# Expert pair loop: activation transpose moved to other PSUM banks and later in the turn, normalised input stored block-major, late ring places re-chosen

A Trainium2 kernel in raw Bass, reviewed for correctness before it was run.

## The reference

~~~python
import math
import jax, jax.numpy as jnp
from jax import lax
import numpy as np
D_MODEL = 1024
BATCH = 1
SEQ = 256
DEPTH = 1
RET_HEADS = 8
RET_HEAD_DIM = 128
RET_WIDTH = RET_HEADS * RET_HEAD_DIM
RET_CHUNK = 128
ROPE_BASE = 10000.0
GN_EPS = 1e-5
POOL_WINDOWS = (2, 4, 8, 16)
POOL_GROUPS = len(POOL_WINDOWS)
POOL_WIDTH = D_MODEL
POOL_GROUP = POOL_WIDTH // POOL_GROUPS
N_BRANCHES = 2
IN_WIDTH = 4 * RET_WIDTH + POOL_WIDTH + N_BRANCHES * D_MODEL
N_EXPERTS = 32
TOP_K = 4
D_FF = D_MODEL
SWIGLU_ALPHA = 1.702
SWIGLU_LIMIT = 7.0
EXPERT_BLOCK = 128
PLE_DIM = 256
RMS_EPS = 1e-6
kernel_name = "hybrid_retention_pool_moe_block"
def rms_norm(x, g):
    xf = x.astype(jnp.float32)
    y = xf * lax.rsqrt(jnp.mean(xf * xf, axis=-1, keepdims=True) + RMS_EPS)
    return (y * g.astype(jnp.float32)).astype(x.dtype)
def rotary(x, positions):
    half = x.shape[-1] // 2
    inv = ROPE_BASE ** (-jnp.arange(half, dtype=jnp.float32) / half)
    ang = positions.astype(jnp.float32)[..., None] * inv
    cos = jnp.cos(ang)[:, :, None, :]
    sin = jnp.sin(ang)[:, :, None, :]
    xf = x.astype(jnp.float32)
    x1, x2 = xf[..., :half], xf[..., half:]
    return jnp.concatenate([x1 * cos - x2 * sin, x2 * cos + x1 * sin], axis=-1)
def retention_chunkwise(q, k, v):
    B, S, H, Dh = q.shape
    N = S // RET_CHUNK
    log_gamma = jnp.log1p(-jnp.exp2(-5.0 - jnp.arange(H, dtype=jnp.float32)))
    qc = q.reshape(B, N, RET_CHUNK, H, Dh)
    kc = k.reshape(B, N, RET_CHUNK, H, Dh)
    vc = v.reshape(B, N, RET_CHUNK, H, Dh)
    idx = jnp.arange(RET_CHUNK, dtype=jnp.float32)
    diff = idx[:, None] - idx[None, :]
    causal = diff >= 0
    dmat = jnp.where(causal[None], jnp.exp(log_gamma[:, None, None] * jnp.where(causal, diff, 0.0)[None]), 0.0)
    scores = jnp.einsum('bnihd,bnjhd->bnhij', qc, kc) * dmat
    inner = jnp.einsum('bnhij,bnjhe->bnihe', scores, vc)
    zeta = jnp.exp(log_gamma[:, None] * (RET_CHUNK - 1.0 - idx)[None])
    kv = jnp.einsum('bnjhd,hj,bnjhe->nbhde', kc, zeta, vc)
    chunk_decay = jnp.exp(log_gamma * RET_CHUNK)[None, :, None, None]
    def step(state, kv_n):
        return state * chunk_decay + kv_n, state
    _, prev = lax.scan(step, jnp.zeros((B, H, Dh, Dh), q.dtype), kv)
    xi = jnp.exp(log_gamma[:, None] * (idx + 1.0)[None])
    cross = jnp.einsum('bnihd,nbhde,hi->bnihe', qc, prev, xi)
    return (inner + cross).reshape(B, S, H, Dh)
def pool_mixer(u, w_pool, pool_scale):
    B, S, C = u.shape
    uf = u.astype(jnp.float32)
    csum = jnp.cumsum(uf, axis=1)
    pos = jnp.arange(S)
    outs = []
    for gi, w in enumerate(POOL_WINDOWS):
        sl = slice(gi * POOL_GROUP, (gi + 1) * POOL_GROUP)
        c = csum[..., sl]
        lagged = jnp.pad(c, ((0, 0), (w, 0), (0, 0)))[:, :S]
        count = jnp.minimum(pos + 1, w).astype(jnp.float32)[None, :, None]
        mixed = ((c - lagged) / count - uf[..., sl]).astype(u.dtype)
        outs.append(jnp.einsum('bsc,cd->bsd', mixed, w_pool[gi]))
    return jnp.concatenate(outs, axis=-1) * pool_scale
def swiglu_clamped(gu):
    gate, up = gu[..., :D_FF], gu[..., D_FF:]
    gate = jnp.minimum(gate, SWIGLU_LIMIT)
    up = jnp.clip(up, -SWIGLU_LIMIT, SWIGLU_LIMIT)
    return (up + 1.0) * (gate * jax.nn.sigmoid(gate * SWIGLU_ALPHA))
def moe(h, w_router, b_router, w_gate_up, b_gate_up, w_down, b_down):
    B, S, D = h.shape
    T = B * S
    A = T * TOP_K
    xt = h.reshape(T, D)
    logits = (xt @ w_router + b_router).astype(jnp.float32)
    top_val, top_idx = lax.top_k(logits, TOP_K)
    top_w = jax.nn.softmax(top_val, axis=-1)
    flat_e = top_idx.reshape(A)
    flat_tok = (jnp.arange(A, dtype=jnp.int32) // TOP_K)
    flat_w = top_w.reshape(A)
    order = jnp.argsort(flat_e)
    sorted_e = flat_e[order]
    counts = jnp.bincount(flat_e, length=N_EXPERTS)
    padded = (counts + EXPERT_BLOCK - 1) // EXPERT_BLOCK * EXPERT_BLOCK
    starts = jnp.cumsum(counts) - counts
    pends = jnp.cumsum(padded)
    pstarts = pends - padded
    rank = jnp.arange(A, dtype=jnp.int32) - starts[sorted_e]
    dest = pstarts[sorted_e] + rank
    n_blocks = (A + EXPERT_BLOCK - 1) // EXPERT_BLOCK + N_EXPERTS
    P = n_blocks * EXPERT_BLOCK
    slot_tok = jnp.full((P,), T, jnp.int32).at[dest].set(flat_tok[order])
    slot_w = jnp.zeros((P,), jnp.float32).at[dest].set(flat_w[order])
    block_e = jnp.clip(jnp.searchsorted(pends, jnp.arange(n_blocks) * EXPERT_BLOCK, side='right'), 0, N_EXPERTS - 1)
    x_pad = jnp.concatenate([xt, jnp.zeros((1, D), xt.dtype)], axis=0)
    xb = x_pad[slot_tok].reshape(n_blocks, EXPERT_BLOCK, D)
    def expert_block(args):
        xblk, e = args
        act = swiglu_clamped(xblk @ w_gate_up[e] + b_gate_up[e])
        return act @ w_down[e] + b_down[e]
    yb = lax.map(expert_block, (xb, block_e)).reshape(P, D)
    yb = yb * slot_w[:, None].astype(yb.dtype)
    y = jnp.zeros((T + 1, D), yb.dtype).at[slot_tok].add(yb)[:T]
    return y.reshape(B, S, D)
def setup_inputs(seed: int = 0) -> dict:
    key = jax.random.key(seed)
    ks = jax.random.split(key, 24)
    f32 = jnp.float32
    nrm = lambda k, shape, scale: jax.random.normal(k, shape, f32) * scale
    L = DEPTH
    return {
        "x": nrm(ks[0], (BATCH, SEQ, D_MODEL), 1.0),
        "p": nrm(ks[1], (DEPTH, BATCH, SEQ, PLE_DIM), 1.0),
        "positions": jnp.broadcast_to(jnp.arange(SEQ, dtype=jnp.int32)[None], (BATCH, SEQ)),
        "g_mix_norm": 1.0 + nrm(ks[2], (L, D_MODEL), 0.05),
        "w_in": nrm(ks[3], (L, D_MODEL, IN_WIDTH), D_MODEL ** -0.5),
        "g_ret_norm": 1.0 + nrm(ks[4], (L, RET_WIDTH), 0.05),
        "w_pool": nrm(ks[5], (L, POOL_GROUPS, POOL_GROUP, POOL_GROUP), POOL_GROUP ** -0.5),
        "pool_scale": 1.0 + nrm(ks[6], (L, POOL_WIDTH), 0.05),
        "w_branch": nrm(ks[7], (L, N_BRANCHES, RET_WIDTH, D_MODEL), RET_WIDTH ** -0.5),
        "w_out": nrm(ks[8], (L, D_MODEL, D_MODEL), D_MODEL ** -0.5),
        "g_ffn_norm": 1.0 + nrm(ks[9], (L, D_MODEL), 0.05),
        "w_router": nrm(ks[10], (L, D_MODEL, N_EXPERTS), D_MODEL ** -0.5),
        "b_router": nrm(ks[11], (L, N_EXPERTS), 0.01),
        "w_gate_up": nrm(ks[12], (L, N_EXPERTS, D_MODEL, 2 * D_FF), D_MODEL ** -0.5),
        "b_gate_up": nrm(ks[13], (L, N_EXPERTS, 2 * D_FF), 0.01),
        "w_down": nrm(ks[14], (L, N_EXPERTS, D_FF, D_MODEL), D_FF ** -0.5),
        "b_down": nrm(ks[15], (L, N_EXPERTS, D_MODEL), 0.01),
        "g_ple_norm": 1.0 + nrm(ks[16], (L, D_MODEL), 0.05),
        "w_ple_gate": nrm(ks[17], (L, D_MODEL, D_MODEL), D_MODEL ** -0.5),
        "w_ple_proj": nrm(ks[18], (L, PLE_DIM, D_MODEL), PLE_DIM ** -0.5),
        "g_final": 1.0 + nrm(ks[19], (D_MODEL,), 0.05),
    }
def reference(x, p, positions, g_mix_norm, w_in, g_ret_norm, w_pool, pool_scale, w_branch, w_out,
              g_ffn_norm, w_router, b_router, w_gate_up, b_gate_up, w_down, b_down,
              g_ple_norm, w_ple_gate, w_ple_proj, g_final):
    B, S, D = x.shape
    for i in range(DEPTH):
        h = rms_norm(x, g_mix_norm[i])
        proj = h @ w_in[i]
        q, k, v, g_ret, u_pool, gate_a, gate_b = jnp.split(
            proj, np.cumsum([RET_WIDTH] * 4 + [POOL_WIDTH, D_MODEL]).tolist(), axis=-1)
        qh = rotary(q.reshape(B, S, RET_HEADS, RET_HEAD_DIM), positions)
        kh = rotary(k.reshape(B, S, RET_HEADS, RET_HEAD_DIM), positions) * (RET_HEAD_DIM ** -0.5)
        vh = v.reshape(B, S, RET_HEADS, RET_HEAD_DIM).astype(jnp.float32)
        ret = retention_chunkwise(qh, kh, vh)
        mu = jnp.mean(ret, axis=-1, keepdims=True)
        var = jnp.mean(jnp.square(ret - mu), axis=-1, keepdims=True)
        ret = ((ret - mu) * lax.rsqrt(var + GN_EPS)).reshape(B, S, RET_WIDTH)
        ret = (ret * g_ret_norm[i].astype(jnp.float32)).astype(x.dtype)
        y_ret = jax.nn.silu(g_ret) * ret
        y_pool = pool_mixer(u_pool, w_pool[i], pool_scale[i])
        branch_a = y_ret @ w_branch[i, 0]
        branch_b = y_pool @ w_branch[i, 1]
        merged = jax.nn.sigmoid(gate_a) * branch_a + jax.nn.sigmoid(gate_b) * branch_b
        x = x + merged @ w_out[i]
        h2 = rms_norm(x, g_ffn_norm[i])
        x = x + moe(h2, w_router[i], b_router[i], w_gate_up[i], b_gate_up[i], w_down[i], b_down[i])
        h3 = rms_norm(x, g_ple_norm[i])
        ple_gate = jax.nn.sigmoid(h3 @ w_ple_gate[i])
        x = x + ple_gate * (p[i].astype(x.dtype) @ w_ple_proj[i])
    return rms_norm(x, g_final)
_drawn_inputs = setup_inputs
def setup_inputs(seed=0):
    import zlib
    import numpy as np
    out = dict(_drawn_inputs(seed))
    spreads = {}
    factors = {'b_gate_up': 8.0, 'b_down': 8.0, 'g_ple_norm': 7.371}
    for name, (base, spread) in spreads.items():
        noise = np.random.default_rng([zlib.crc32(name.encode()), seed]).standard_normal(out[name].shape)
        drawn = base * np.exp(spread * noise) if base else spread * noise
        out[name] = __import__('jax').numpy.asarray(drawn.astype(out[name].dtype))
    for name, factor in factors.items():
        out[name] = (out[name] * factor).astype(out[name].dtype)
    return out
~~~

## The kernel before

This version passed the check below.

Parts that the change does not touch are left out, as marked.

~~~python
from contextlib import ExitStack
import concourse.bass as bass
from concourse import mybir
F32 = mybir.dt.float32
F32R = mybir.dt.float32r
I32 = mybir.dt.int32
ALU = mybir.AluOpType
ACT = mybir.ActivationFunctionType
AX = mybir.AxisListType
P = 128
SEQ, D = 256, 1024
TILES = SEQ // P
KD = D // P
HEADS = 8
N_EXPERTS, TOP_K = 32, 4
WINDOWS = (2, 4, 8, 16)
BLOCK = 64
BLOCKS_MAX = SEQ // BLOCK
RMS_EPS, GN_EPS = 1e-6, 1e-5
LIMIT, ALPHA = 7.0, 1.702
BIG = 3.0e38
TWO_PI_HI, TWO_PI_MID = 6.28125, 0.0019350051879882812
TWO_PI_LO = 6.283185307179586 - TWO_PI_HI - TWO_PI_MID
ROUND = 12582912.0
SLOTS, SLOT = 20, 2048
N = 512
COLUMN_BLOCKS = [0, 1, 2, 3, 4, 5, 8, 9, 6, 7, 10, 11, 12, 13]
POOL_AFTER = 12
MIXER_SLOTS = 6
POOL_CHUNK = 2 * POOL_AFTER
BRANCH, OUT = len(COLUMN_BLOCKS), len(COLUMN_BLOCKS) + 4
MIXER_BLOCKS = OUT + 2
MIXER_CHUNKS = 2 * MIXER_BLOCKS + 1
PARTS = 4
PIECE = 2 * N
PIECES = 6
PAIRS = N_EXPERTS // 2
UNITS = 2
UP_ROWS, DOWN_ROWS = UNITS, 2 * UNITS
UPS, DOWNS = 2 * KD // UNITS, KD // UNITS
PER_TURN = UPS + DOWNS
PLACES = SLOTS // UNITS
FINE = 2 * KD
MIXER_BUFFERS = (8, 7, 2, 4, 6, 3, 5, "hT")
FINE_UNITS = (12, 13, 14, 15, 0, 1, 2, 3, 8, 9, 10, 11, 4, 5, 6, 7)
LATE_PLACES = (8, 9) if UNITS == 2 else (4,)
BIGS = (PAIRS - 1) * PER_TURN + DOWNS
ALL_USED = FINE + BIGS
ROUTE_TURN, BIAS_TURN, EMBED_TURN = 11, 12, 13
PLE_BLOCK = MIXER_BLOCKS
PROJ_UNIT, P_UNIT = 18, 19
PLE_RAW = (4, 5, 16, 17)
LAST_DOWN = (0, 1, 2, 3, 12, 13, 14, 15)
MORE_PLACES = PLACES - 1
class Ring:
    def __init__(self):
        free = [(0, at) for at in LATE_PLACES]
        free += [(f + UNITS, FINE_UNITS[f] // UNITS) for f in range(0, FINE, UNITS)]
        self.place, self.free_at, self.nth = [], [], []
        had = [0] * PLACES
        self.retired = None
        for g in range(BIGS):
            if self.retired is None and g >= (EMBED_TURN - 2) * PER_TURN and free[0][1] == PLACES - 1:
                self.retired = (g, free.pop(0)[0])
            last = g >= BIGS - DOWNS
            taken = next(i for i, (_, at) in enumerate(free) if not last or UNITS * at in LAST_DOWN)
            value, at = free.pop(taken)
            had[at] += 1
            self.place.append(at)
            self.free_at.append(value)
            self.nth.append(had[at])
            if not last:
                free.append((FINE + g + 1, at))
        self.had = had
        self.raw_free = [max(value for value, at in free + [(self.retired[1], PLACES - 1)] if at == unit // UNITS)
                         for unit in PLE_RAW]
RING = Ring()
def chunk_of(piece):
# ... lines 79 to 82 left out
IDENT, INVF = 0, P
EARLY = INVF + 64
TRI = EARLY
ONES = TRI + P
IOTA = ONES + P
EYE = IOTA + BLOCKS_MAX * BLOCK + BLOCK
DMAT = EYE + N_EXPERTS
ZETA = DMAT + HEADS * P
XI = ZETA + HEADS
POOLM = XI + HEADS
N_CONST = POOLM + 3 * len(WINDOWS) * P
G_MIX, G_RET, G_POOL, G_FFN, G_PLE, G_HG = (KD * i for i in range(6))
class ExpertSemaphores:
    def __init__(self, sem, tag):
        self.onehot_ready = sem(tag + "_onehot_ready")
        self.gathered = sem(tag + "_gathered")
        self.hg_ready = sem(tag + "_hg_ready")
        self.sel_ready = sem(tag + "_sel_ready")
        self.gate_ready = sem(tag + "_gate_ready")
        self.up_read = sem(tag + "_up_read")
        self.sig_ready = sem(tag + "_sig_ready")
        self.act_ready = sem(tag + "_act_ready")
        self.act_xposed = sem(tag + "_act_xposed")
        self.actT_ready = sem(tag + "_actT_ready")
        self.os_ready = sem(tag + "_os_ready")
        self.sw_ready = sem(tag + "_sw_ready")
# ... lines 109 to 120 left out
def build(nc, t):
    ctx = ExitStack()
    with ctx:
        def sem(name):
            return ctx.enter_context(nc.semaphore(name))
        def sb(name, shape, over=None, before=0):
            views = []
            if over:
                with ExitStack() as freed:
                    if before:
                        freed.enter_context(nc.sbuf_tensor(name + "_before", [P, before], F32))
                    for n, part in over:
                        views.append(freed.enter_context(nc.sbuf_tensor(n, part, F32R)))
            return [ctx.enter_context(nc.sbuf_tensor(name, shape, F32))] + views
# ... lines 135 to 140 left out
        B = {i: sb(f"B{i}", [P, 2048])[0] for i in (0, 1)}
# ... lines 142 to 148 left out
        bias_split = ctx.enter_context(nc.sbuf_tensor("bias_split", [P, 2 * D], F32R))
        sel = ctx.enter_context(nc.sbuf_tensor("sel", [P, P], F32R))
# ... lines 151 to 155 left out
        ps = ctx.enter_context(nc.psum_tensor("ps", [P, 8, N], F32))
# ... lines 157 to 191 left out
        EP = N_EXPERTS + 2
# ... lines 193 to 270 left out
        SUM_BANKS = (4, 5, 6, 7)
# ... lines 272 to 339 left out
        left_body = {n: sem(f"left_body_{n}") for n in ("sp", "pe", "act", "dve")}
        def more_pairs(name, eng, body, skipped, before=None):
            top_count = eng.value_load(count_top[0:1, 0:1], min_val=0, max_val=SEQ)
            with eng.If(top_count > BLOCK):
# ... lines 344 to 358 left out
        def _(sp):
# ... lines 360 to 370 left out
            for i, g in enumerate((t["g_mix_norm"], t["g_ret_norm"], t["pool_scale"], t["g_ffn_norm"], t["g_ple_norm"])):
                sp.dma_start(vec_rows[KD * i:KD * (i + 1), :], g[0].rearrange("(k p) -> k p", p=P)).then_inc(vec_loaded, 16)
            sp.dma_start(hg_rows, t["g_ffn_norm"][0].rearrange("(m q) -> m q", q=UP_ROWS * P)).then_inc(vec_loaded, 16)
            sp.dma_start(pos_int, t["positions"][0].rearrange("(i p) -> i p", p=P)).then_inc(vec_loaded, 16)
            w_in = t["w_in"][0].rearrange("(k p) n -> p k n", p=P)
# ... lines 376 to 394 left out
            def load_fine(unit):
# ... lines 396 to 398 left out
                w = t["w_gate_up"][0, e, UP_ROWS * P * m:UP_ROWS * P * (m + 1), :].rearrange("(p j) n -> p j n", j=UP_ROWS)
                sp.dma_start(ring[:, unit, :], w[:, c % UP_ROWS, :]).then_inc(fine_loaded[unit], 16)
            def load_up(at, m, e):
                w = t["w_gate_up"][0, bass.ds(e, 1), UP_ROWS * P * m:UP_ROWS * P * (m + 1), :]
                sp.dma_start(place(at), w.rearrange("e (p j) n -> p (e j n)", j=UP_ROWS)).then_inc(loaded[at], 16)
            def load_down(at, m, e):
                w = t["w_down"][0, bass.ds(e, 1), DOWN_ROWS * P * m:DOWN_ROWS * P * (m + 1), :]
# ... lines 406 to 474 left out
            for n in range(2):
                for half in range(2):
                    at = 2 * n + half
                    sp.wait_ge(used, RING.raw_free[at])
                    sp.dma_start(ring[:, PLE_RAW[at], :].rearrange("p (k n) -> p k n", k=4),
                                 w_gate[:, 4 * half:4 * half + 4, n * N:(n + 1) * N]).then_inc(gate_loaded[at], 16)
            for i in range(TILES):
                sp.wait_ge(scaled, i + 1)
# ... lines 483 to 486 left out
        def _(pe):
            def mm(out, lhsT, rhs, start, stop):
                return pe.matmul(out, lhsT, rhs, start=start, stop=stop, skip_group_check=True)
            def transpose_bank(src, bank, j, done):
                for kk in range(2):
                    for i in range(TILES):
# ... lines 493 to 495 left out
                last.then_inc(done, 1)
            def transpose16(src, done, free=None):
                for j in range(KD // 2):
                    if free:
                        semaphore, value, per_bank = free
                        pe.wait_ge(semaphore, value + per_bank * j)
                    transpose_bank(src, 4 + j, j, done)
            def products(piece, part, i, parts, n_bank):
# ... lines 504 to 511 left out
                return last
            def project(block, parts, n_bank, ready=None):
                for part in range(PARTS):
                    if ready:
# ... lines 516 to 630 left out
            transpose16(ret, yrT_psum, free=(ypT_ready, 2, 2))
            def merged_to_width(half):
                pe.wait_ge(branch_read, 2 * half + 2)
                for j in (2 * half, 2 * half + 1):
                    transpose_bank(merged, 4 + j, j, mT_psum)
            for unit in range(4):
# ... lines 637 to 644 left out
                if unit == 2:
                    merged_to_width(0)
            def finish_by_tile(half, n):
                pieces = [(2 * half + which, PARTS * OUT + 6 + which) for which in range(2)]
                for part, piece in pieces:
# ... lines 650 to 655 left out
            for turn in range(4):
                half, n = turn // 2, turn % 2
                if turn == 3:
                    finish_by_tile(half, n)
                    continue
                for which in range(2):
                    part, piece = 2 * half + which, PARTS * OUT + 2 * turn + which
                    pe.wait_ge(mT_ready, part + 1)
                    pe.wait_ge(lo_ready, piece + 1)
# ... lines 665 to 681 left out
            for c in range(KD):
                if c < 4:
                    pe.wait_ge(hT_first, c + 1)
                if c >= 4 and c % 2 == 0:
                    pe.wait_ge(hT_ready, KD + c // 2 - 1)
                last = mm(ps[0:N_EXPERTS, 0, 0:SEQ], w_router[:, c, :], hT[:, c, :], c == 0, c == KD - 1)
# ... lines 688 to 693 left out
            up_bias(first, 0, range(0, 3))
            pe.wait_ge(mask_ready, 1)
            mm(ps[:, 4, 0:2 * N_EXPERTS], tri, mask_flat, True, False)
            mm(ps[:, 4, N_EXPERTS:2 * N_EXPERTS], ones, mask[:, 0, :], False, True).then_inc(route_psum, 1)
            up_bias(first, 0, range(3, 4))
            def gather(s, pair):
                pe.wait_ge(s.onehot_ready, pair + 1)
                for b in range(2):
                    for c in range(KD // 2):
                        for i in range(TILES):
                            k = 4 * b + c
                            last = mm(ps[:, 6 + b, c * P:(c + 1) * P],
                                      xn[:, i, UP_ROWS * P * (k // UP_ROWS) + k % UP_ROWS:UP_ROWS * P * (k // UP_ROWS + 1):UP_ROWS],
                                      onehot[:, i, :], i == 0, i == TILES - 1)
                    last.then_inc(s.gathered, 1)
            def both(s, pair, weights, lhsT, c, width, bank, frees):
                for n in range(width // N):
                    for h in range(2):
                        last = mm(ps[h * BLOCK:(h + 1) * BLOCK, bank + n, :], lhsT[:, c, h * BLOCK:(h + 1) * BLOCK],
                                  weights(s, pair, h, c)[:, n * N:(n + 1) * N], width == D and c == 0, c == KD - 1)
                        if frees and n == width // N - 1:
                            last.then_inc(s.chunk_used, 1)
            def gate_up(s, pair):
                per = 1 if is_fine(s, pair) else UP_ROWS
                for c in range(KD):
                    if c % 4 == 0:
                        pe.wait_ge(s.hg_ready, 2 * pair + 1 + c // 4)
                    for h in range(2):
                        up_ready(pe, s, pair, h, c)
                    both(s, pair, up_weights, hg, c, 2 * D, 0, c % per == per - 1)
            def act_to_width(s, pair):
                for half in range(2):
                    pe.wait_ge(s.act_ready, 2 * pair + (half + 1 if DOWN_ROWS == 4 else 2))
                    for j in range(4):
                        c = 4 * half + j
                        start = DOWN_ROWS * P * (c // DOWN_ROWS)
                        last = pe.transpose(ps[:, 6 + half, j * P:(j + 1) * P],
                                            gate[:, start + c % DOWN_ROWS:start + DOWN_ROWS * P:DOWN_ROWS], ident)
                    last.then_inc(s.act_xposed, 1)
            def down(s, pair, bank=4):
                for c in range(KD):
                    if c % 4 == 0:
                        pe.wait_ge(s.actT_ready, 2 * pair + 1 + c // 4)
                    for h in range(2):
                        down_ready(pe, s, pair, h, c)
                    both(s, pair, down_weights, actT, c, D, bank, c % DOWN_ROWS == DOWN_ROWS - 1)
            def scatter_weights(s, pair):
                pe.wait_ge(s.sw_ready, pair + 1)
                for i in range(TILES):
                    last = pe.transpose(ps[:, 3, i * P:(i + 1) * P], weighted[:, i, :], ident)
                last.then_inc(s.swt_done, 1)
            def scatter(s, pair, actT_read=None):
                pe.wait_ge(s.st_ready, pair + 1)
                pe.wait_ge(s.os_ready, pair + 1)
                for i in range(4):
                    n, tile = i // 2, i % 2
                    if actT_read is not None and n:
                        pe.wait_ge(s.actT_ready, actT_read + i - 2)
                    mm(ps[:, SUM_BANKS[i], :], scatterT[:, tile * P:(tile + 1) * P],
                       slot_rows[:, n * N:(n + 1) * N], True, True).then_inc(s.scattered, 1)
            def project_ple(turn):
                pe.wait_ge(first.up_read, turn + 1)
                pe.wait_ge(p_loaded, 16)
                pe.wait_ge(proj_loaded, 16)
                for c in range(2):
                    for i in range(TILES):
                        last = pe.transpose(ps[:, 3, c * SEQ + i * P:c * SEQ + (i + 1) * P],
                                            p_in[:, i, c * P:(c + 1) * P], ident)
                last.then_inc(pT_psum, 1)
                pe.wait_ge(pT_ready, 1)
# ... lines 764 to 770 left out
            def route_rest(turn):
                pe.wait_ge(comb_ready, 1)
                pe.wait_ge(first.up_read, turn + 1)
                for i in range(TILES):
                    pe.transpose(ps[0:N_EXPERTS, 3, i * P:(i + 1) * P], comb[:, i, 0:N_EXPERTS], ident)
                for i in range(TILES):
                    last = mm(ps[0:1, 3, SEQ:SEQ + N_EXPERTS], ones[:, 0:1], mask[:, i, :], i == 0, i == TILES - 1)
                last.then_inc(route_psum, 1)
                pe.wait_ge(route_ready, 1)
            def output_bias(turn):
                pe.wait_ge(late_loaded, 32)
                pe.wait_ge(route_ready, 1)
                pe.wait_ge(first.up_read, turn + 1)
                for i in range(4):
                    n, tile = i // 2, i % 2
                    mm(ps[:, i, :], combT[:, tile * P:(tile + 1) * P], b_down[:, n * N:(n + 1) * N],
                       True, True).then_inc(bias_psum, 1)
                pe.wait_ge(bias_read, 4)
            def pair_turn(turn, is_first=False, is_last=False):
                if not is_first:
                    pe.wait_ge(first.up_read, turn)
                    scatter_weights(first, turn - 2)
                pe.wait_ge(first.hg_ready, 2 * turn + 2)
                act_to_width(first, turn - 1)
                pe.wait_ge(first.up_read, turn)
                up_bias(first, turn, range(0, 3))
                if not is_first:
                    pe.wait_ge(first.st_ready, turn - 1)
                up_bias(first, turn, range(3, 4))
                if not is_first:
                    scatter(first, turn - 2, 2 * turn - 1)
                gate_up(first, turn)
                if is_first:
                    pe.wait_ge(first.actT_ready, 2 * turn)
                else:
                    pe.wait_ge(first.acc_done, 4 * turn - 4)
                if not is_last:
                    gather(first, turn + 1)
                down(first, turn - 1)
            pe.wait_ge(xn_ready, TILES)
            gather(first, 0)
            gate_up(first, 0)
            gather(first, 1)
            pair_turn(1, is_first=True)
            for turn in range(2, PAIRS):
                pair_turn(turn, is_last=turn == PAIRS - 1)
                if turn == ROUTE_TURN:
                    route_rest(turn)
                if turn == BIAS_TURN:
                    output_bias(turn)
                if turn == EMBED_TURN:
                    project_ple(turn)
            pe.wait_ge(first.up_read, PAIRS)
            scatter_weights(first, PAIRS - 2)
            act_to_width(first, PAIRS - 1)
            scatter(first, PAIRS - 2, 2 * PAIRS - 1)
            scatter_weights(first, PAIRS - 1)
            down(first, PAIRS - 1, 0)
            pe.wait_ge(first.acc_done, 4 * (PAIRS - 1))
            scatter(first, PAIRS - 1)
            def body(j, e, low):
                pe.wait_ge(first.acc_done, 4 * PAIRS)
                gather(more, j)
                up_bias(more, j)
                gate_up(more, j)
                pe.wait_ge(more.up_read, j + 1)
                scatter_weights(more, j)
                act_to_width(more, j)
                down(more, j)
                scatter(more, j)
                pe.wait_ge(more.pair_done, j + 1)
            def skipped():
                for s, n in ((more.gathered, 2), (more.chunk_used, PER_TURN), (more.swt_done, 1),
                             (more.act_xposed, 2), (more.scattered, 4)):
                    pe.sem_inc(s, n)
            more_pairs("pe", pe, body, skipped)
# ... lines 847 to 852 left out
        def _(pool):
# ... lines 854 to 862 left out
            pool.wait_ge(ss_ready, TILES)
            root(rstd, ss, D, RMS_EPS)
            pool.wait_ge(var_ready, 1)
            root(var, var, P, GN_EPS)
            for turn in range(2):
                pool.wait_ge(ss_ready, TILES * (turn + 2))
                root(rstd, ss, D, RMS_EPS)
            for i in range(TILES):
                pool.wait_ge(half_squares, TILES + i + 1)
                step(nc.gpsimd.tensor_tensor(ss[:, i:i + 1], ss_half[:, 0, i:i + 1], ss_half[:, 1, i:i + 1], ALU.add))
                root(rstd[:, i:i + 1], ss[:, i:i + 1], D, RMS_EPS)
        @block.scalar
        def _(act_eng):
# ... lines 876 to 878 left out
            def split_hi(end):
                for p in range(split[0], end):
                    if p % 2 == 0:
                        piece_loaded(e, p)
                    if p >= PIECES:
                        e.wait_ge(piece_used, p - PIECES + 1)
                    nc.scalar.copy(split_of(p)[:, 0, :], piece_of(p)).then_inc(hi_ready, 1)
                split[0] = max(end, split[0])
            def high(parts, psum, n, g, done, bank=4, blocks=range(KD)):
                for c in blocks:
                    if c % 2 == 0:
                        e.wait_ge(psum, n + c // 2 + 1)
                    nc.scalar.activation(parts[0][:, c, :], ps[:, bank + c // 2, (c % 2) * SEQ:(c % 2 + 1) * SEQ], ACT.Copy,
                                         scale=vecs[:, g + c:g + c + 1]).then_inc(done, 1)
            e.wait_ge(vecs_read, 1)
            high(hT_parts, xT_psum, 0, G_MIX, hT_hi, 4, range(0, 4))
# ... lines 895 to 909 left out
            def copies_qk(n):
                for j in range(4):
                    e.wait_ge(qkT_psum, 4 * n + j + 1)
                    nc.scalar.copy((qT, kT)[n][:, 2 * j:2 * j + 2, :], bank_cols(4 + j, 2)).then_inc(qkT_ready, 1)
            def read_block(j, dst, func):
                n = j % 2
                split_hi(ahead(j))
                e.wait_ge(piece_used, PARTS * (j + 1))
                for i in range(TILES):
                    nc.scalar.activation(dst[:, i, n * N:(n + 1) * N], ps[:, 2 * n + i, :], func,
                                         scale=rstd[:, i:i + 1]).then_inc(read_act, 1)
            def read_kv(g):
                e.wait_ge(ret_psum, 5 * g + 3)
                nc.scalar.copy(kv, ps[:, 6, :]).then_inc(kv_ready, 1)
            for j in range(4):
                split_hi(ahead(j))
            e.wait_ge(rstd_ready, 1)
            read_block(4, v, ACT.Copy)
            e.wait_ge(bias_loaded, 32)
            nc.scalar.copy(bias_all, bias_raw).then_inc(bias_hi, 1)
            copies_qk(0)
            read_block(5, v, ACT.Copy)
            copies_qk(1)
            e.wait_ge(rotated, 8)
            read_block(6, u, ACT.Copy)
            read_kv(0)
            read_block(7, u, ACT.Copy)
            def silu_block(j):
                n = j % 2
                split_hi(ahead(j))
                e.wait_ge(piece_used, PARTS * (j + 1))
                for i in range(TILES):
                    nc.scalar.activation(silu_g[:, i, n * N:(n + 1) * N], ps[:, 2 * n + i, :], ACT.Sigmoid,
                                         scale=rstd[:, i:i + 1]).then_inc(sig_g, 1)
            e.wait_ge(bias_ready, 1)
            silu_block(8)
# ... lines 946 to 952 left out
            for j in range(4):
                e.wait_ge(pool_psum, j + 1)
                nc.scalar.copy(mixedT[:, 2 * j:2 * j + 2, :], bank_cols(4 + j, 2)).then_inc(mixT_ready, 1)
            e.dma_start(w_router, t["w_router"][0].rearrange("(k p) n -> p k n", p=P)).then_inc(router_loaded, 16)
            e.dma_start(b_router, t["b_router"].to_broadcast([P, N_EXPERTS])).then_inc(router_loaded, 16)
# ... lines 958 to 964 left out
            for j in range(4):
                split_hi(ahead(BRANCH + 2) if j < 2 else ahead(OUT))
                e.wait_ge(mT_psum, j + 1)
                nc.scalar.copy(mergedT_parts[0][:, 2 * j:2 * j + 2, :], bank_cols(4 + j, 2)).then_inc(mT_hi, 1)
            for c in range(4):
                if c % 2 == 0:
                    e.wait_ge(xT_psum, 4 + c // 2 + 1)
                nc.scalar.activation(hT[:, c, :], ps[:, 4 + c // 2, (c % 2) * SEQ:(c % 2 + 1) * SEQ], ACT.Copy,
                                     scale=vecs[:, G_FFN + c:G_FFN + c + 1]).then_inc(hT_first, 1)
            for i in range(TILES):
                e.wait_ge(x_ready, TILES + i + 1)
                nc.scalar.activation(xn[:, i, :], x[:, i, :], ACT.Square,
                                     accum_out=ss[:, i:i + 1]).then_inc(ss_ready, 1)
            e.wait_ge(rstd_ready, 3)
            for i in range(TILES):
                nc.scalar.activation(xn[:, i, :], x[:, i, :], ACT.Copy, scale=rstd[:, i:i + 1]).then_inc(xn_ready, 1)
            e.wait_ge(exp_in, 1)
            for i in range(TILES):
                nc.scalar.activation(expo[:, i, :], logit[:, i, 0:N_EXPERTS], ACT.Exp,
                                     bias=neg[:, i:i + 1]).then_inc(exp_ready, 1)
            def sigmoid(s, pair):
                e.wait_ge(s.gate_ready, pair + 1)
                nc.scalar.activation(gate, gate, ACT.Sigmoid, scale=ALPHA).then_inc(s.sig_ready, 1)
            def read_actT(s, pair):
                for half in range(2):
                    e.wait_ge(s.act_xposed, 2 * pair + half + 1)
                    nc.scalar.copy(B[1][:, D + half * N:D + (half + 1) * N], ps[:, 6 + half, :]).then_inc(s.actT_ready, 1)
            def read_down(s, pair, bank=4):
                e.wait_ge(s.chunk_used, used_down(s, pair))
                nc.scalar.copy(slot_rows, two_banks(bank)).then_inc(s.os_ready, 1)
            def pair_turn(turn):
                read_actT(first, turn - 1)
                sigmoid(first, turn)
                e.wait_ge(first.act_ready, 2 * turn + 2)
                read_down(first, turn - 1)
            sigmoid(first, 0)
            for turn in range(1, PAIRS):
                pair_turn(turn)
                if turn == EMBED_TURN:
                    e.wait_ge(pT_psum, 1)
                    nc.scalar.copy(pT, bank_cols(3, 2)).then_inc(pT_ready, 1)
            read_actT(first, PAIRS - 1)
            read_down(first, PAIRS - 1, 0)
            def body(j, ex, low):
                e.wait_ge(first.scattered, 4 * PAIRS)
                sigmoid(more, j)
                read_actT(more, j)
                read_down(more, j)
                e.wait_ge(more.pair_done, j + 1)
            def skipped():
                for s, n in ((more.sig_ready, 1), (more.actT_ready, 2), (more.os_ready, 1)):
                    e.sem_inc(s, n)
            more_pairs("act", e, body, skipped)
            e.wait_ge(used, ALL_USED)
            split_hi(PARTS * PLE_BLOCK + PARTS)
            high(tail_parts, xT_psum, 8, G_PLE, hT_hi, bank=0)
            split_hi(PARTS * PLE_BLOCK + PARTS + 1)
            for i in range(TILES):
# ... lines 1023 to 1027 left out
            def gate_half(n, i):
                if n and i == 0:
                    e.wait_ge(gate_first_tile, 1)
                else:
                    e.wait_ge(piece_used, PARTS * (PLE_BLOCK + n + 1))
                nc.scalar.activation(ple_gate[:, n, i, :], ps[:, 4 + 2 * n + i, :], ACT.Sigmoid,
                                     scale=rstd[:, i:i + 1]).then_inc(gate_sig, 1)
            def square_half(n, i):
                e.wait_ge(x_ready, 2 * TILES + 4 + 2 * n + i + 1)
                if n or i:
                    e.wait_ge(half_squares, 2 * n + i)
                nc.scalar.activation(tail_scratch[:, 0:N], x[:, i, n * N:(n + 1) * N], ACT.Square,
                                     accum_out=ss_half[:, n, i:i + 1]).then_inc(half_squares, 1)
            def scale_first(i):
                e.wait_ge(scaled_gain, i + 1)
                e.wait_ge(rstd_ready, 5 + i)
                nc.scalar.activation(result[:, i, 0:N], result[:, i, 0:N], ACT.Copy, scale=rstd[:, i:i + 1]).then_inc(scaled, 1)
            gate_half(0, 0)
            gate_half(0, 1)
# ... lines 1047 to 1053 left out
        def _(dve):
            ve = nc.vector
            counts_of = {}
            order = [vec_order]
            def step(ins, s=None):
                s = s or order[0]
                c = counts_of.setdefault(id(s), Count())
# ... lines 1061 to 1076 left out
            def split_lo(end):
# ... lines 1078 to 1081 left out
                split[0] = max(end, split[0])
            def low(parts, g, high, n, done, bank=4, blocks=range(KD)):
                for c in blocks:
                    if c % 2 == 0:
# ... lines 1086 to 1228 left out
            for i in range(TILES):
                step(ve.max(top[:, i, :], logit[:, i, 0:N_EXPERTS]))
            step(ve.tensor_scalar(neg.unsqueeze(2), top[:, :, 0:1], -1.0, None, ALU.mult), exp_in)
            step(ve.memset(top[:, :, TOP_K:8], BIG))
            for i in range(TILES):
                step(ve.match_replace(marked[:, i, :], top[:, i, :], logit[:, i, :], -BIG))
            step(ve.tensor_scalar(mask, marked[:, :, 0:N_EXPERTS], -BIG, None, ALU.is_equal), mask_ready)
            dve.wait_ge(route_psum, 1)
            step(ve.scalar_tensor_tensor(rank[:, :, 0:N_EXPERTS],
# ... lines 1238 to 1252 left out
            def make_onehot(s, experts, lows=(0, 0)):
                for h, (e, low) in enumerate(zip(experts, lows)):
                    for i in range(TILES):
                        last = h == 1 and i == TILES - 1
                        (step if last else post)(ve.tensor_scalar(onehot[:, i, h * BLOCK:(h + 1) * BLOCK],
                                                                  const[:, IOTA + low:IOTA + low + BLOCK],
                                                                  rank[:, i, bass.ds(e, 1)], None, ALU.is_equal),
                                                 s.onehot_ready if last else order[0])
            def mark_first_slots():
# ... lines 1262 to 1264 left out
            def make_weighted(s, experts, lows=(0, 0)):
                for h, (e, low) in enumerate(zip(experts, lows)):
                    for i in range(TILES):
                        last = h == 1 and i == TILES - 1
                        step(ve.tensor_scalar(weighted[:, i, h * BLOCK:(h + 1) * BLOCK],
                                              const[:, IOTA + low:IOTA + low + BLOCK],
                                              rank[:, i, bass.ds(e, 1)], comb[:, i, bass.ds(e, 1)],
                                              ALU.is_equal, ALU.mult), s.sw_ready if last else None)
            def read_gather(s, pair):
                for b in range(2):
                    dve.wait_ge(s.gathered, 2 * pair + b + 1)
                    g = vecs[:, G_HG + 4 * b:G_HG + 4 * b + 4]
                    step(ve.tensor_tensor(hg[:, 4 * b:4 * b + 4, :], bank_cols(6 + b, 4), across(g, P), ALU.mult), s.hg_ready)
            def clamp(s, pair):
                dve.wait_ge(s.chunk_used, used_up(s, pair))
                step(ve.tensor_scalar(gate, two_banks(0), LIMIT, None, ALU.min))
                step(ve.tensor_scalar(up, two_banks(2), LIMIT, -LIMIT, ALU.min, ALU.max), s.up_read)
            def activate(s, pair):
                step(ve.scalar_tensor_tensor(up, up, 1.0, gate, ALU.add, ALU.mult), s.gate_ready)
                dve.wait_ge(s.sig_ready, pair + 1)
                for half in range(2):
                    columns = slice(half * N, (half + 1) * N)
                    step(ve.tensor_tensor(gate[:, columns], up[:, columns], gate[:, columns], ALU.mult), s.act_ready)
            def read_weights(s, pair):
                dve.wait_ge(s.swt_done, pair + 1)
                step(ve.tensor_copy(scatterT, ps[:, 3, 0:SEQ]), s.st_ready)
            def accumulate(s, pair):
                for i in range(4):
                    dve.wait_ge(s.scattered, 4 * pair + i + 1)
                    n, tile = i // 2, i % 2
                    z = x[:, tile, n * N:(n + 1) * N]
                    step(ve.tensor_tensor(z, z, ps[:, SUM_BANKS[i], :], ALU.add), s.acc_done)
            def pair_turn(turn, is_first=False, is_last=False):
                if not is_first:
                    read_weights(first, turn - 2)
                    accumulate(first, turn - 2)
                if not is_last:
                    make_onehot(first, (2 * turn + 2, 2 * turn + 3))
                make_weighted(first, (2 * turn - 2, 2 * turn - 1))
                clamp(first, turn)
                if not is_last:
                    select_bias(first, (2 * turn + 2, 2 * turn + 3))
                activate(first, turn)
                if not is_last:
                    read_gather(first, turn + 1)
            def read_ple():
# ... lines 1311 to 1315 left out
            def add_output_bias():
                for i in range(4):
                    dve.wait_ge(bias_psum, i + 1)
                    n, tile = i // 2, i % 2
                    z = x[:, tile, n * N:(n + 1) * N]
                    step(ve.tensor_tensor(z, z, ps[:, i, :], ALU.add), bias_read)
            mark_first_slots()
            softmax()
            read_gather(first, 0)
            make_onehot(first, (2, 3))
            clamp(first, 0)
            select_bias(first, (2, 3))
            activate(first, 0)
            read_gather(first, 1)
            pair_turn(1, is_first=True)
            def per_turn(s, order_sem):
                return {s.onehot_ready: 1, s.sw_ready: 1, s.gate_ready: 1, s.up_read: 1, s.acc_done: 4,
                        s.act_ready: 2, s.hg_ready: 2, s.st_ready: 1, s.sel_ready: 1,
                        order_sem: 3 + 3 + 1 + 1}
            for turn in range(2, PAIRS):
                pair_turn(turn, is_last=turn == PAIRS - 1)
                if turn == ROUTE_TURN:
                    read_route()
                if turn == BIAS_TURN:
                    add_output_bias()
                if turn == EMBED_TURN:
                    read_ple()
            read_weights(first, PAIRS - 2)
            make_weighted(first, (N_EXPERTS - 2, N_EXPERTS - 1))
            accumulate(first, PAIRS - 2)
            read_weights(first, PAIRS - 1)
            accumulate(first, PAIRS - 1)
            more_turn = per_turn(more, more.order)
            def body(j, e, low):
# ... lines 1350 to 1355 left out
                clamp(more, j)
                activate(more, j)
                read_weights(more, j)
                accumulate(more, j)
# ... lines 1360 to 1416 left out
_INS = ["x", "p", "positions", "g_mix_norm", "w_in", "g_ret_norm", "w_pool", "pool_scale", "w_branch", "w_out",
        "g_ffn_norm", "w_router", "b_router", "w_gate_up", "b_gate_up", "w_down", "b_down", "g_ple_norm",
        "w_ple_gate", "w_ple_proj", "g_final"]
def kernel(**inputs):
# ... lines 1421 to 1426 left out
    tensors = {n[3:]: nc.dram_tensor(n, a.shape, mybir.dt.from_np(a.dtype), kind="ExternalInput").ap()
               for n, a in arrays.items()}
    tensors["y"] = nc.dram_tensor("out_y", (1, SEQ, D), F32, kind="ExternalOutput").ap()
# ... lines 1430 to 1432 left out
~~~

## The change

The change lets the tensor engine start the next pair's gate/up products sooner. The transposes of the finished activations now come after `gate_up`, in banks 4 and 5 just ahead of the down products, instead of in banks 6 and 7 before it. `xn` is written block by block, so that the gather reads contiguous stationary columns. The first activation is split around `read_gather(first, 1)`. The ring keeps the two chunks before the last downs off the places those downs need, so the last down weights can load early.

~~~diff
--- before.py
+++ after.py
@@ -61,10 +61,10 @@
         self.retired = None
         for g in range(BIGS):
             if self.retired is None and g >= (EMBED_TURN - 2) * PER_TURN and free[0][1] == PLACES - 1:
                 self.retired = (g, free.pop(0)[0])
-            last = g >= BIGS - DOWNS
-            taken = next(i for i, (_, at) in enumerate(free) if not last or UNITS * at in LAST_DOWN)
+            last, late = g >= BIGS - DOWNS, g >= BIGS - DOWNS - 2
+            taken = next(i for i, (_, at) in enumerate(free) if not late or last == (UNITS * at in LAST_DOWN))
             value, at = free.pop(taken)
             had[at] += 1
             self.place.append(at)
             self.free_at.append(value)
@@ -702,9 +702,9 @@
                     for c in range(KD // 2):
                         for i in range(TILES):
                             k = 4 * b + c
                             last = mm(ps[:, 6 + b, c * P:(c + 1) * P],
-                                      xn[:, i, UP_ROWS * P * (k // UP_ROWS) + k % UP_ROWS:UP_ROWS * P * (k // UP_ROWS + 1):UP_ROWS],
+                                      xn[:, i, k * P:(k + 1) * P],
                                       onehot[:, i, :], i == 0, i == TILES - 1)
                     last.then_inc(s.gathered, 1)
             def both(s, pair, weights, lhsT, c, width, bank, frees):
                 for n in range(width // N):
@@ -720,15 +720,15 @@
                         pe.wait_ge(s.hg_ready, 2 * pair + 1 + c // 4)
                     for h in range(2):
                         up_ready(pe, s, pair, h, c)
                     both(s, pair, up_weights, hg, c, 2 * D, 0, c % per == per - 1)
-            def act_to_width(s, pair):
+            def act_to_width(s, pair, bank=4):
                 for half in range(2):
                     pe.wait_ge(s.act_ready, 2 * pair + (half + 1 if DOWN_ROWS == 4 else 2))
                     for j in range(4):
                         c = 4 * half + j
                         start = DOWN_ROWS * P * (c // DOWN_ROWS)
-                        last = pe.transpose(ps[:, 6 + half, j * P:(j + 1) * P],
+                        last = pe.transpose(ps[:, bank + half, j * P:(j + 1) * P],
                                             gate[:, start + c % DOWN_ROWS:start + DOWN_ROWS * P:DOWN_ROWS], ident)
                     last.then_inc(s.act_xposed, 1)
             def down(s, pair, bank=4):
                 for c in range(KD):
@@ -741,15 +741,13 @@
                 pe.wait_ge(s.sw_ready, pair + 1)
                 for i in range(TILES):
                     last = pe.transpose(ps[:, 3, i * P:(i + 1) * P], weighted[:, i, :], ident)
                 last.then_inc(s.swt_done, 1)
-            def scatter(s, pair, actT_read=None):
+            def scatter(s, pair):
                 pe.wait_ge(s.st_ready, pair + 1)
                 pe.wait_ge(s.os_ready, pair + 1)
                 for i in range(4):
                     n, tile = i // 2, i % 2
-                    if actT_read is not None and n:
-                        pe.wait_ge(s.actT_ready, actT_read + i - 2)
                     mm(ps[:, SUM_BANKS[i], :], scatterT[:, tile * P:(tile + 1) * P],
                        slot_rows[:, n * N:(n + 1) * N], True, True).then_inc(s.scattered, 1)
             def project_ple(turn):
                 pe.wait_ge(first.up_read, turn + 1)
@@ -786,25 +784,22 @@
                     mm(ps[:, i, :], combT[:, tile * P:(tile + 1) * P], b_down[:, n * N:(n + 1) * N],
                        True, True).then_inc(bias_psum, 1)
                 pe.wait_ge(bias_read, 4)
             def pair_turn(turn, is_first=False, is_last=False):
+                pe.wait_ge(first.up_read, turn)
                 if not is_first:
-                    pe.wait_ge(first.up_read, turn)
                     scatter_weights(first, turn - 2)
-                pe.wait_ge(first.hg_ready, 2 * turn + 2)
-                act_to_width(first, turn - 1)
-                pe.wait_ge(first.up_read, turn)
                 up_bias(first, turn, range(0, 3))
                 if not is_first:
                     pe.wait_ge(first.st_ready, turn - 1)
                 up_bias(first, turn, range(3, 4))
                 if not is_first:
-                    scatter(first, turn - 2, 2 * turn - 1)
+                    pe.wait_ge(first.hg_ready, 2 * turn + 2)
+                    scatter(first, turn - 2)
                 gate_up(first, turn)
-                if is_first:
-                    pe.wait_ge(first.actT_ready, 2 * turn)
-                else:
+                if not is_first:
                     pe.wait_ge(first.acc_done, 4 * turn - 4)
+                act_to_width(first, turn - 1)
                 if not is_last:
                     gather(first, turn + 1)
                 down(first, turn - 1)
             pe.wait_ge(xn_ready, TILES)
@@ -821,10 +816,10 @@
                 if turn == EMBED_TURN:
                     project_ple(turn)
             pe.wait_ge(first.up_read, PAIRS)
             scatter_weights(first, PAIRS - 2)
-            act_to_width(first, PAIRS - 1)
-            scatter(first, PAIRS - 2, 2 * PAIRS - 1)
+            scatter(first, PAIRS - 2)
+            act_to_width(first, PAIRS - 1, 1)
             scatter_weights(first, PAIRS - 1)
             down(first, PAIRS - 1, 0)
             pe.wait_ge(first.acc_done, 4 * (PAIRS - 1))
             scatter(first, PAIRS - 1)
@@ -976,20 +971,22 @@
                 nc.scalar.activation(xn[:, i, :], x[:, i, :], ACT.Square,
                                      accum_out=ss[:, i:i + 1]).then_inc(ss_ready, 1)
             e.wait_ge(rstd_ready, 3)
             for i in range(TILES):
-                nc.scalar.activation(xn[:, i, :], x[:, i, :], ACT.Copy, scale=rstd[:, i:i + 1]).then_inc(xn_ready, 1)
+                in_order = x[:, i, :].rearrange("p (m q j) -> p m j q", q=P, j=UP_ROWS)
+                by_block = xn[:, i, :].rearrange("p (m j q) -> p m j q", q=P, j=UP_ROWS)
+                nc.scalar.activation(by_block, in_order, ACT.Copy, scale=rstd[:, i:i + 1]).then_inc(xn_ready, 1)
             e.wait_ge(exp_in, 1)
             for i in range(TILES):
                 nc.scalar.activation(expo[:, i, :], logit[:, i, 0:N_EXPERTS], ACT.Exp,
                                      bias=neg[:, i:i + 1]).then_inc(exp_ready, 1)
             def sigmoid(s, pair):
                 e.wait_ge(s.gate_ready, pair + 1)
                 nc.scalar.activation(gate, gate, ACT.Sigmoid, scale=ALPHA).then_inc(s.sig_ready, 1)
-            def read_actT(s, pair):
+            def read_actT(s, pair, bank=4):
                 for half in range(2):
                     e.wait_ge(s.act_xposed, 2 * pair + half + 1)
-                    nc.scalar.copy(B[1][:, D + half * N:D + (half + 1) * N], ps[:, 6 + half, :]).then_inc(s.actT_ready, 1)
+                    nc.scalar.copy(B[1][:, D + half * N:D + (half + 1) * N], ps[:, bank + half, :]).then_inc(s.actT_ready, 1)
             def read_down(s, pair, bank=4):
                 e.wait_ge(s.chunk_used, used_down(s, pair))
                 nc.scalar.copy(slot_rows, two_banks(bank)).then_inc(s.os_ready, 1)
             def pair_turn(turn):
@@ -1002,9 +999,9 @@
                 pair_turn(turn)
                 if turn == EMBED_TURN:
                     e.wait_ge(pT_psum, 1)
                     nc.scalar.copy(pT, bank_cols(3, 2)).then_inc(pT_ready, 1)
-            read_actT(first, PAIRS - 1)
+            read_actT(first, PAIRS - 1, 1)
             read_down(first, PAIRS - 1, 0)
             def body(j, ex, low):
                 e.wait_ge(first.scattered, 4 * PAIRS)
                 sigmoid(more, j)
@@ -1276,16 +1273,22 @@
                     g = vecs[:, G_HG + 4 * b:G_HG + 4 * b + 4]
                     step(ve.tensor_tensor(hg[:, 4 * b:4 * b + 4, :], bank_cols(6 + b, 4), across(g, P), ALU.mult), s.hg_ready)
             def clamp(s, pair):
                 dve.wait_ge(s.chunk_used, used_up(s, pair))
+                if s is first and pair:
+                    dve.wait_ge(s.act_xposed, 2 * pair)
                 step(ve.tensor_scalar(gate, two_banks(0), LIMIT, None, ALU.min))
                 step(ve.tensor_scalar(up, two_banks(2), LIMIT, -LIMIT, ALU.min, ALU.max), s.up_read)
-            def activate(s, pair):
+            def add_and_gate(s=first):
                 step(ve.scalar_tensor_tensor(up, up, 1.0, gate, ALU.add, ALU.mult), s.gate_ready)
+            def finish_activation(s, pair):
                 dve.wait_ge(s.sig_ready, pair + 1)
                 for half in range(2):
                     columns = slice(half * N, (half + 1) * N)
                     step(ve.tensor_tensor(gate[:, columns], up[:, columns], gate[:, columns], ALU.mult), s.act_ready)
+            def activate(s, pair):
+                add_and_gate(s)
+                finish_activation(s, pair)
             def read_weights(s, pair):
                 dve.wait_ge(s.swt_done, pair + 1)
                 step(ve.tensor_copy(scatterT, ps[:, 3, 0:SEQ]), s.st_ready)
             def accumulate(s, pair):
@@ -1324,10 +1327,11 @@
             read_gather(first, 0)
             make_onehot(first, (2, 3))
             clamp(first, 0)
             select_bias(first, (2, 3))
-            activate(first, 0)
+            add_and_gate()
             read_gather(first, 1)
+            finish_activation(first, 0)
             pair_turn(1, is_first=True)
             def per_turn(s, order_sem):
                 return {s.onehot_ready: 1, s.sw_ready: 1, s.gate_ready: 1, s.up_read: 1, s.acc_done: 4,
                         s.act_ready: 2, s.hg_ready: 2, s.st_ready: 1, s.sel_ready: 1,
~~~

## The check

The check is the build for the chip, then a run in the instruction-level simulator with its race detector on. The run must end, and the outputs must be finite and agree with the reference within bounds. The ways it can end:

A. it passes
B. a data race: two accesses to the same memory (SBUF, PSUM or DRAM) that nothing orders, a PSUM bank conflict among them
C. a semaphore race: a wait that different increments can meet, or an increment or clear that is not ordered with a wait and can change what the wait sees
D. deadlock or hang: instructions wait on each other for ever, whether the build finds the cycle, the simulator stops, or the run times out
E. NaN or inf turns up in an output or on the way
F. wrong values: finite, but they differ from the reference by more than the check allows
G. a read of memory that was never written or still holds another tile's data, or an access out of bounds
H. the build refuses the kernel: no space, an operand or instruction that the hardware rules do not allow, or a check of the builder such as low-precision accumulation
I. the chip stops the program with an error

## The review, before the run

**Banks 4 and 5, the place that deserves the least trust.** `act_to_width(s, pair, bank=4)` transposes half 0 into bank 4 and half 1 into bank 5. ScalarE empties them in `read_actT` with two copies, each adding 1 to `actT_ready`. `down(first, turn - 1)` then accumulates into the same two banks.

`down` itself is unchanged. At c = 0 it waits `pe.wait_ge(s.actT_ready, 2 * pair + 1 + c // 4)`, which is 2·pair+1, so only the copy of half 0 is known to be done. The wait for 2·pair+2 comes at c = 4.

`both` loops `for n in range(width // N)` with width D, so c = 0 already writes bank 4 and bank 5, with start set. The write to bank 5 is therefore not ordered after ScalarE's read `ps[:, 5, :]` of half 1.

A transitive order was sought.
- After raising `act_xposed` for half 1, PE runs only `gather(turn + 1)` and `down`.
- The gather waits for `onehot_ready`, which VectorE raises before `clamp`, with no link to this ScalarE copy.
- `down_ready` concerns weight loads, and the SP loads follow PE's own `used` counts.
- `acc_done` is waited for before the transposes.

Nothing closes the gap. For pair 0 the wait is for 1 while the bank 5 copy raises 2.

In most turns the 16 gather matmuls give ScalarE time. Turn 15 has no gather, and the `more` body calls `down` straight after `act_to_width`. There, two bank 4 matmuls are all that separates the half 0 signal from the bank 5 write. By the Trainium skill's PSUM page, a PE write and a ScalarE read of one bank and quadrant at once is a collision, not a stall.

The old code was safe: transposes in banks 6 and 7, `down` in 4 and 5, and the scatter into 6 and 7 waited for each half.

**The last pair is safe.** `act_to_width(first, PAIRS - 1, 1)` uses banks 1 and 2, and `down(..., 0)` uses 0 and 1. The only shared bank, 1, holds half 0, which the c = 0 wait covers.

**Other PSUM reuse.**
- Scatter into 6 and 7 follows `hg_ready >= 2*turn+2`, so `read_gather(turn)` is done. Scatter into 4 and 5 follows `os_ready`. Safe.
- Transposes into 4 and 5 follow `acc_done >= 4*turn-4`, which covers pairs 0 to turn−2. Safe.
- Bank 3: `up_read`, then `swt_done`, `st_ready`, then the bias. Safe.

**`gate`.** The transposes of pair turn−1 now run after `gate_up(turn)`. `clamp` gains `act_xposed >= 2*pair`, exactly the two halves of each earlier pair. Safe.

**`hg` at the start.** `read_gather(first, 1)` before `finish_activation` overwrites `hg` only after `clamp(first, 0)` waited for `gate_up(0)`. Safe.

**Deadlock.** `clamp(t)` needs `act_to_width(t-1)`, which needs `act_ready` of t−1 and accumulation of t−2. Both come earlier on VectorE. ScalarE's `read_actT`, `sigmoid`, `read_down` order still fits. No cycle.

**Ring.** Place 9 retires at g = 141. Chunk 178 takes place 4 (used 189), 179 takes 5 (190), and 180 to 183 take 7, 0, 1, 6 (186, 187, 188, 194). Each wait names a chunk PE uses earlier. The raw PLE places 2 and 8 still free at 191 and 193.

**Layout.** `xn` block k = 2m+j holds `x[m, q, j]`, the same columns the old step-2 slice picked. The ScalarE access has three free dims and stays inside each partition. No other reader of `xn` is visible.

**Numerics and counts.** The arithmetic is the same, and increments per turn are unchanged, including those in `skipped`.

Chances: A 8%, B 83%, C 2%, D 2%, E 0.5%, F 2%, G 1%, H 1%, I 0.5%.
Forecast: B.

## The result

The version failed with a data race.

~~~text
PsumBankConflict: PSUM bank conflict (core 0): PE WRITE(ps) and the earlier Activation READ(ps) both use PSUM bank 5, partitions 0-31, and nothing orders them: the earlier instruction is Activation instruction #169 and engine PE is only synchronized with Activation instructions through #168. Two engines may not access one 2048-byte PSUM bank within the same 32-partition quadrant at the same time, reads included and whether or not their bytes overlap (here partitions 0-127 on Activation and 0-63 on PE): the bank is one single-ported RAM per partition and the hardware does not arbitrate. On trn2 the NEFF runs to completion and NRT reports TRAINIUM_NC_ERROR_TYPE_PSUM_COLLISION (NRT_EXEC_COMPLETED_WITH_ERR, code 1004), a colliding read can return corrupted data and a colliding Activation or DVE write is mostly dropped; measured for every pairing of a PE write, an Activation read or write and a DVE read or write in one block, clean across quadrants and across banks. Order the two with a semaphore wait, or put them on different banks. (neuron-cc's scheduler fences such pairs, in a pass concourse does not run; Tile serializes the accesses to each PSUM bank.)
Prior Instruction I-5558 : ACT TensorCopy wait:S[first_act_xposed]>=2 out=[dt.float32@B1_set+1536:[[2048, 128], [1, 512]]] in=[dt.float32@ps_set+2560:[[4096, 128], [1, 512]]]  update:S[first_actT_ready]++1
Current Instruction I-2294 :  PE Matmult out=[dt.float32@ps_set+2560:[[4096, 64], [1, 512]]] in=[dt.float32@ring_set+8704:[[40960, 128], [1, 512]], dt.float32@B1_set+1024:[[2048, 128], [1, 64]]] start_tensor_calc=True stop_tensor_calc=False tile_size=(128, 64) tile_position=(0, 0) 
~~~

## The repair

A later version passed the same check. Against the failing version:

~~~diff
--- before.py
+++ after.py
@@ -795,18 +795,19 @@
                 if not is_first:
                     pe.wait_ge(first.hg_ready, 2 * turn + 2)
                     scatter(first, turn - 2)
                 gate_up(first, turn)
                 if not is_first:
                     pe.wait_ge(first.acc_done, 4 * turn - 4)
                 act_to_width(first, turn - 1)
                 if not is_last:
                     gather(first, turn + 1)
+                pe.wait_ge(first.actT_ready, 2 * turn)
                 down(first, turn - 1)
             pe.wait_ge(xn_ready, TILES)
             gather(first, 0)
             gate_up(first, 0)
             gather(first, 1)
             pair_turn(1, is_first=True)
             for turn in range(2, PAIRS):
                 pair_turn(turn, is_last=turn == PAIRS - 1)
                 if turn == ROUTE_TURN:
@@ -824,19 +825,19 @@
             pe.wait_ge(first.acc_done, 4 * (PAIRS - 1))
             scatter(first, PAIRS - 1)
             def body(j, e, low):
                 pe.wait_ge(first.acc_done, 4 * PAIRS)
                 gather(more, j)
                 up_bias(more, j)
                 gate_up(more, j)
                 pe.wait_ge(more.up_read, j + 1)
                 scatter_weights(more, j)
-                act_to_width(more, j)
+                act_to_width(more, j, 6)
                 down(more, j)
                 scatter(more, j)
                 pe.wait_ge(more.pair_done, j + 1)
             def skipped():
                 for s, n in ((more.gathered, 2), (more.chunk_used, PER_TURN), (more.swt_done, 1),
                              (more.act_xposed, 2), (more.scattered, 4)):
                     pe.sem_inc(s, n)
             more_pairs("pe", pe, body, skipped)
             pe.wait_ge(x_ready, 2 * TILES + 4)
@@ -999,19 +1000,19 @@
                 pair_turn(turn)
                 if turn == EMBED_TURN:
                     e.wait_ge(pT_psum, 1)
                     nc.scalar.copy(pT, bank_cols(3, 2)).then_inc(pT_ready, 1)
             read_actT(first, PAIRS - 1, 1)
             read_down(first, PAIRS - 1, 0)
             def body(j, ex, low):
                 e.wait_ge(first.scattered, 4 * PAIRS)
                 sigmoid(more, j)
-                read_actT(more, j)
+                read_actT(more, j, 6)
                 read_down(more, j)
                 e.wait_ge(more.pair_done, j + 1)
             def skipped():
                 for s, n in ((more.sig_ready, 1), (more.actT_ready, 2), (more.os_ready, 1)):
                     e.sem_inc(s, n)
             more_pairs("act", e, body, skipped)
             e.wait_ge(used, ALL_USED)
             split_hi(PARTS * PLE_BLOCK + PARTS)
             high(tail_parts, xT_psum, 8, G_PLE, hT_hi, bank=0)
~~~

## Which parts matter

Each of these was run through the same check:

- only the part of the repair at lines 804 to 804 (from `down(first, turn - 1)`) of the failing version: passed the check
- only the part of the repair at lines 833 to 833 (from `act_to_width(more, j)`) of the failing version: failed with a data race, as before
- only the part of the repair at lines 1008 to 1008 (from `read_actT(more, j)`) of the failing version: failed with a data race, as before

## Why

The fault lies between `act_to_width(s, pair, bank=4)` and `down(s, pair, bank=4)`. The change moved the activation transposes into banks 4 and 5, where the down products also accumulate. The wait inside `down` was left as it stood.

**Order of events in turn 1.** PE runs `act_to_width(first, 0)`, with half 0 in bank 4 and half 1 in bank 5. ScalarE empties them with two copies in `read_actT(first, 0)`, and each adds 1 to `actT_ready`. PE goes on to `gather(first, 2)` and then to `down(first, 0)`.

At c = 0 `down` waits on `pe.wait_ge(s.actT_ready, 2 * pair + 1 + c // 4)`, which is 1. That covers only the copy of half 0. The wait for 2 comes at c = 4. But `both` runs `for n in range(width // N)` with width D, so c = 0 writes bank 4 for both h and then bank 5.

**The message fits.**
- The earlier instruction waits for `first_act_xposed` >= 2, reads `ps_set+2560` (5 × 512, so bank 5) and writes `B1_set+1536`, which is D + 512. It is the half 1 copy of pair 0.
- The later one writes `ps_set+2560` with stationary `B1_set+1024` over 64 columns and `start_tensor_calc=True`. It is c = 0, h = 0, n = 1, the third matmul of `down(first, 0)`.
- "#169" against "#168" fits the two consecutive copies, of which PE has waited only for the first.

The version before was ordered. Transposes used banks 6 and 7, and the later users of those banks waited: the scatter for `actT_ready` at 2·turn−1 and 2·turn, the first turn with `pe.wait_ge(first.actT_ready, 2 * turn)` ahead of its gather. The change removed these waits with the old banks and put none in front of the new user of bank 5.

**The repair.** The line that counts is `pe.wait_ge(first.actT_ready, 2 * turn)` before `down(first, turn - 1)`. For pair turn−1, 2·turn is the value after both copies, so both banks are empty before the first matmul. This part alone passed the check. It is a true ordering, not a silenced report.

The other two parts, `act_to_width(more, j, 6)` and `read_actT(more, j, 6)`, each failed alone with a data race, as before. Neither touches the reported place. They belong together, since either alone has PE and ScalarE using different banks.

By the code, the `more` body has the same gap: `down(more, j)` follows `act_to_width(more, j)` directly with the same c = 0 wait. Moving the transposes to banks 6 and 7 closes it there without another wait.

The run with only the wait in place passed with the body still on banks 4 and 5. The evidence does not say why. The body stands under `with eng.If(top_count > BLOCK):`, and whether the check's inputs take that branch is not shown. No run shows the body's gap being hit.

The ring choice, the block-major `xn`, the new wait in `clamp`, the split activation and the last pair's banks 1 and 2 are untouched by the repair, and the repaired version passed with them.

## On a chip

Yes, it can do harm. The Trainium skill's PSUM page says a PE write meeting a ScalarE read in one bank and quadrant raises `PSUM_COLLISION` and can return wrong data. By the code, a late copy would also read down sums where half 1 of the activations stood. Whether the two would overlap in time on a chip was not run.

## The review in hindsight

The review was right on letter, place and mechanism. The deciding step was to set the wait at c = 0 against the banks that `both` writes at c = 0: "For pair 0 the wait is for 1 while the bank 5 copy raises 2." The search for a transitive order through the gather, `down_ready` and `acc_done` then closed the other ways out.

One remark carries less weight than it may seem to. The review says that in most turns the gather "give[s] ScalarE time" and points to turn 15 and the `more` body as the tight cases. The check reported pair 0, in turn 1, which does have a gather. It judges whether something orders the accesses, not how long lies between them. The `more` body, named as an equal case, is open by the code but was not shown to be hit.

## What to carry to other kernels

When a PSUM result moves to other banks, list every later writer of the new banks and check that its wait covers the last read of each one. The waits that guarded the old banks do not move by themselves. A wait staged by half of the operand (here 1 at c = 0 and 2 at c = 4) guards that half of the operand, not all the output banks: the first step of an accumulation may write all of its banks. Other work placed between a read on one engine and a write on another is no order; it takes a semaphore wait that follows, directly or through other waits, from the reader's completion.
